# A change to a kernel

A Trainium2 kernel in raw Bass. Each change is traced through the code before it is run; then its result is given, and at the end why.

## The inputs

From the reference program:

~~~python
D_MODEL = 1024
BATCH = 1
SEQ = 256
DEPTH = 2
N_MIXERS = 3
Q_BLOCK = 128
ROPE_THETA = 500000.0
EPS = 1e-6
MAX_POS_OFFSET = 4096
SB_HEADS = 8
SB_HEAD_DIM = D_MODEL // SB_HEADS
MLA_HEADS = 8
MLA_Q_LORA = 256
MLA_KV_LORA = 128
MLA_NOPE_DIM = 128
MLA_ROPE_DIM = 64
MLA_V_DIM = D_MODEL // MLA_HEADS
DSA_HEADS = 8
DSA_KV_HEADS = 2
DSA_HEAD_DIM = 128
DSA_ROT_DIM = DSA_HEAD_DIM // 4
IDX_HEADS = 8
IDX_DIM = 64
IDX_ROT_DIM = IDX_DIM // 4
DSA_TOPK_MAX = 256
DSA_IN_WIDTH = (DSA_HEADS * DSA_HEAD_DIM + 2 * DSA_KV_HEADS * DSA_HEAD_DIM
                + IDX_HEADS * IDX_DIM + IDX_DIM + IDX_HEADS)
D_FF = 2816
N_EXPERTS = 8
TOP_K = 2
D_FF_EXPERT = 1408
kernel_name = 'hybrid_sb_mla_dsa_moe_adaln'
_drawn_inputs = setup_inputs
def setup_inputs(seed: int = 0) -> dict:
    key = jax.random.key(seed)
    keys = iter(jax.random.split(key, 40))
    def nrm(shape, scale):
        return jax.random.normal(next(keys), shape, jnp.float32) * scale
    def gain(shape):
        return 1.0 + nrm(shape, 0.02)
    d = D_MODEL
    n_a, n_b, n_c = _n_layers_of(N_MIXERS, 0), _n_layers_of(N_MIXERS, 1), _n_layers_of(N_MIXERS, 2)
    n_dense, n_moe = _n_layers_of(2, 0), _n_layers_of(2, 1)
    x = nrm((BATCH, SEQ, d), 1.0)
    c = nrm((BATCH, d), 1.0)
    offset = jax.random.randint(next(keys), (BATCH, 1), 0, MAX_POS_OFFSET, dtype=jnp.int32)
    positions = offset + jnp.arange(SEQ, dtype=jnp.int32)[None, :]
    return {
        'x': x,
        'c': c,
        'positions': positions,
        'ada_w': nrm((DEPTH, d, 6 * d), 0.5 * d ** -0.5),
        'ada_b': nrm((DEPTH, 6 * d), 0.02),
        'norm_g': gain((DEPTH, 4, d)),
        'sb_w_in': nrm((n_a, d, 3 * SB_HEADS * SB_HEAD_DIM), d ** -0.5),
        'sb_w_out': nrm((n_a, SB_HEADS * SB_HEAD_DIM, d), (SB_HEADS * SB_HEAD_DIM) ** -0.5),
        'mla_w_in': nrm((n_b, d, MLA_Q_LORA + MLA_KV_LORA + MLA_ROPE_DIM), d ** -0.5),
        'mla_g_q': gain((n_b, MLA_Q_LORA)),
        'mla_w_q_up': nrm((n_b, MLA_Q_LORA, MLA_HEADS * (MLA_NOPE_DIM + MLA_ROPE_DIM)), MLA_Q_LORA ** -0.5),
        'mla_g_kv': gain((n_b, MLA_KV_LORA)),
        'mla_w_kv_up': nrm((n_b, MLA_KV_LORA, MLA_HEADS * (MLA_NOPE_DIM + MLA_V_DIM)), MLA_KV_LORA ** -0.5),
        'mla_w_out': nrm((n_b, MLA_HEADS * MLA_V_DIM, d), (MLA_HEADS * MLA_V_DIM) ** -0.5),
        'dsa_w_in': nrm((n_c, d, DSA_IN_WIDTH), d ** -0.5),
        'dsa_g_kidx': gain((n_c, IDX_DIM)),
        'dsa_w_out': nrm((n_c, DSA_HEADS * DSA_HEAD_DIM, d), (DSA_HEADS * DSA_HEAD_DIM) ** -0.5),
        'ffn_w_gu': nrm((n_dense, d, 2 * D_FF), d ** -0.5),
        'ffn_w_down': nrm((n_dense, D_FF, d), D_FF ** -0.5),
        'moe_w_router': nrm((n_moe, d, N_EXPERTS), d ** -0.5),
        'moe_b_router': nrm((n_moe, N_EXPERTS), 0.01),
        'moe_w_gu': nrm((n_moe, N_EXPERTS, d, 2 * D_FF_EXPERT), d ** -0.5),
        'moe_w_down': nrm((n_moe, N_EXPERTS, D_FF_EXPERT, d), D_FF_EXPERT ** -0.5),
    }
def setup_inputs(seed=0):
    import zlib
    import numpy as np
    out = dict(_drawn_inputs(seed))
    spreads = {}
    factors = {'mla_g_q': 5.632, 'mla_g_kv': 3.383, 'moe_b_router': 3.139}
    for name, (base, spread) in spreads.items():
        noise = np.random.default_rng([zlib.crc32(name.encode()), seed]).standard_normal(out[name].shape)
        drawn = base * np.exp(spread * noise) if base else spread * noise
        out[name] = __import__('jax').numpy.asarray(drawn.astype(out[name].dtype))
    for name, factor in factors.items():
        out[name] = (out[name] * factor).astype(out[name].dtype)
    return out
~~~

## The kernel

This version passes the check below. Parts that the changes do not touch are left out, as marked.

~~~python
from contextlib import ExitStack
import concourse.bass as bass
from concourse import mybir
F32 = mybir.dt.float32
F32R = mybir.dt.float32r
I32 = mybir.dt.int32
ALU = mybir.AluOpType
ACT = mybir.ActivationFunctionType
AX = mybir.AxisListType
P = 128
T = 256
TC = T // P
D = 1024
DC = D // P
# ... lines 15 to 21 left out
HR = ROPE // 2
# ... lines 23 to 28 left out
EW = (4, 4, 3)
# ... lines 30 to 45 left out
NROWS = 21
def trunk(nc, x_d, c_d, pos_d, ada_w, ada_b, norm_g, sb_w_in, sb_w_out, mla_w_in, mla_g_q, mla_w_q_up,
# ... lines 48 to 94 left out
    no_of = {m: n for n, m in weight_no.items()}
# ... lines 96 to 109 left out
        at = (a * EFC + f0[g]) * 512
# ... lines 111 to 119 left out
    with ctx:
        cursor = [(nc.sbuf_base + 63) // 32 * 32]
        def sb(name, shape, dt=F32, at=None):
            if at is None:
                at = cursor[0]
                cursor[0] += (4 * piece_elems(shape[1:]) + 31) // 32 * 32
            return nc.alloc_sbuf_tensor_at(name, shape, dt, offset=at)
# ... lines 127 to 131 left out
        xhat = sb("xhat", [P, TC, D])
# ... lines 133 to 137 left out
        ident = sb("ident", [P, P])
# ... lines 139 to 141 left out
        before = sb("before", [P, P])
        turn_half = sb("turn_half", [P, P])
        cols = sb("cols", [P, DC, NROWS])
# ... lines 145 to 153 left out
        rstd = sb("rstd", [P, 8, TC])
# ... lines 155 to 162 left out
        trig = sb("trig", [P, 2, TC, 4, HR])
# ... lines 164 to 182 left out
        blank = sb("blank", [P, D])
# ... lines 184 to 194 left out
        base = cursor[0]
# ... lines 196 to 205 left out
        neg_one_r = sb("neg_one_r", [P, P], F32R, at=base + 37376)
        gT_hi = sb("gT_hi", [P, FC, T], F32R, at=base)
# ... lines 208 to 214 stand in the diff
        qra = sb("qra", [P, 4, T], at=base + 15360)
        qrT = sb("qrT", [P, 4, T], at=base + 19456)
# ... lines 217 to 263 left out
        NB = 3
# ... lines 265 to 269 left out
        ps = ctx.enter_context(nc.psum_tensor("ps", [P, 8, 512], F32))
        def sem(name):
            return ctx.enter_context(nc.semaphore(name))
        landed = [sem(f"landed{r}") for r in range(R)]
        s_x, s_rows, s_small, s_out = sem("s_x"), sem("s_rows"), sem("s_small"), sem("s_out")
        freed = sem("freed")
        hi_done = sem("hi_done")
# ... lines 277 to 289 left out
        gate_mm, gate_ok, bias_in = sem("gate_mm"), sem("gate_ok"), sem("bias_in")
        s_gain = [sem(f"s_gain{w}") for w in range(2)]
# ... lines 292 to 298 stand in the diff
        ev_qkv, v_c0 = sem("ev_qkv"), sem("v_c0")
        z_mm, ln_ok, sp_ok, sphi, splo = sem("z_mm"), sem("ln_ok"), sem("sp_ok"), sem("sphi"), sem("splo")
# ... lines 301 to 305 left out
        trig_a, trig_ok = sem("trig_a"), sem("trig_ok")
        trig_mm, trigT_ok = sem("trig_mm"), sem("trigT_ok")
# ... lines 308 to 321 left out
        s_blank = sem("s_blank")
# ... lines 323 to 351 left out
        def paired_piece(n, third, q):
# ... lines 353 to 355 left out
            half = slice(512 * (q // 4), 512 * (q // 4) + 512)
# ... lines 357 to 367 left out
        def _(sp):
# ... lines 369 to 373 left out
            for n, (_, _, src, shape) in enumerate(stream):
                if n >= R:
                    sp.wait_ge(freed, n - R + 1)
# ... lines 377 to 384 left out
            for rows_d in (x_rows, y_rows):
                sp.dma_start(rows_d.rearrange("(p v) n -> p v n", p=P),
                             blank[:, :].unsqueeze(1).broadcast_to([P, VISITS + 1, D])).then_inc(s_blank, 16)
            def visit_experts(lo, hi):
                with sp.Fori(lo, hi) as i:
                    for k in range(NK):
                        sp.wait_ge(freed, N0 + k - R + 1 + NK * i)
                        src, shape = expert_piece(i - lo, k)
# ... lines 393 to 399 left out
        def _(pool):
            pool.memset(ones[:, :], 1.0).then_inc(consts, 1)
            pool.memset(neg_one[:, :], -1.0).then_inc(consts, 1)
            pool.memset(blank[:, :], 0.0).then_inc(consts, 1)
            pool.memset(turn_half[:, :], 0.0).then_inc(consts, 1)
            pool.memset(ident[:, :], 0.0).then_inc(consts, 1)
# ... lines 406 to 409 left out
            pool.affine_select(out=ident[:, :], in_=ident[:, :], compare_op=ALU.not_equal, fill=1.0, base=0,
# ... lines 411 to 424 left out
            def gate_bias(n):
                l, w = gates[n]
                seg = 3 * w + 2
                pool.wait_ge(freed, ada_no[(l, seg // 2, DC - 1)] + 1)
# ... lines 429 to 443 left out
            pool.wait_ge(s_blank, 32)
            pool.wait_ge(xhat_done, TC * 4)
            pool.wait_ge(row_ok, 1)
            for r in range(2):
                for c in range(TC):
                    n = TC * r + c
                    pool.indirect_dma_start(x_rows, bass.IndirectOffsetOnAxis(ap=row_in[:, n:n + 1], axis=0),
                                            xhat[:, c, :], None).then_inc(s_rows_x, 16)
# ... lines 452 to 473 left out
        def _(act):
# ... lines 475 to 481 left out
            def hi(m):
# ... lines 483 to 493 left out
                act.activation(split_of(m)[0][:, 0:cols_n], ring[n % R][:, 0:cols_n], ACT.Copy).then_inc(hi_done, 1)
# ... lines 495 to 561 left out
            def copy_later_rows():
                for b in range(2):
                    act.wait_ge(tr_done, 3 + b)
                    act.activation(t32[:, 4 + 2 * b:6 + 2 * b, :].rearrange("p k t -> p (k t)"), ps[:, 6 + b, :], ACT.Copy)\
                        .then_inc(x47_ok, 1)
            def modulated_hi(v, b0=0, first_half=True, second_half=True):
# ... lines 568 to 578 left out
                def upper(k0, k1):
                    act.activation(hT_hi[:, k0:k1, :], t32[:, k0:k1, :], ACT.Copy).then_inc(hThi, 1)
# ... lines 581 to 609 left out
            def head_hi(g):
                act.wait_ge(pv_mm, g + 1)
                act.activation(hT_hi[:, 4 * g:4 * g + 4, :].rearrange("p h t -> p (h t)"),
                               ps[:, 2 * g:2 * g + 2, :].rearrange("p b n -> p (b n)"), ACT.Copy).then_inc(oT_hi, 1)
# ... lines 614 to 616 left out
            act.activation(cond[:, :], cols[:, :, COND_ROW], ACT.Silu).then_inc(cond_ok, 1)
# ... lines 618 to 624 left out
            for c in range(TC):
                act.wait_ge(rstd_done, c + 1)
                act.activation(xhat[:, c, :], x[:, c, :], ACT.Copy, scale=rstd[:, 0, c:c + 1]).then_inc(xhat_done, 1)
# ... lines 628 to 646 left out
            def stick_upper(g):
                act.wait_ge(z_mm, 2)
                act.wait_ge(sp_ok, g + 1)
                act.activation(stick_hi[g][:, :, :], stick[g][:, :, :], ACT.Copy).then_inc(sphi, 1)
# ... lines 651 to 655 left out
            for g in range(4):
# ... lines 657 to 660 left out
                for b in range(2):
                    act.activation(qkT[:, h + 2 * b:h + 2 * b + 2, s * T:(s + 1) * T],
                                   ps[:, 2 * g + b, :].rearrange("p (a t) -> p a t", a=2), ACT.Copy,
                                   scale=(float(P) ** -0.5 if s == 0 else 1.0)).then_inc(ev_qkv, 1)
                if g == 2:
                    act.wait_ge(trig_a, 1)
                    for r in range(4):
                        ins = act.activation(trig[:, :, :, r, :], ang[:, :, :, :], ACT.Sin)
                    ins.then_inc(trig_ok, 1)
# ... lines 670 to 688 left out
            warm(ACT.Sqrt)
            early_squares(0, 1, 4, M + 3, junk)
            hi(M + 5)
# ... lines 692 to 697 stand in the diff
                act.activation(gT_hi[:, 2 * j:2 * j + 2, :], hid[j % 2][:, :, :], ACT.Copy).then_inc(gThi, 1)
            for j in range(FG):
                hi(M + 2 * j + 2)
# ... lines 701 to 713 left out
            hi(M + FG)
            warm(ACT.Sqrt)
# ... lines 716 to 723 stand in the diff
            act.activation(cT_hi[:, 0:2, :], cT[:, 0:2, :], ACT.Copy).then_inc(cThi, 1)
            act.activation(sq[:, 0:2, :].rearrange("p k t -> p (k t)"), ps[:, 0, :], ACT.Square).then_inc(sq_ok, 1)
            act.wait_ge(used, M + 2)
            act.activation(sq[:, 2, :], ps[:, 1, 0:T], ACT.Square).then_inc(sq_ok, 1)
            act.activation(kra[:, :], ps[:, 1, T:2 * T], ACT.Copy).then_inc(kra_ok, 1)
            hi(M + 3)
            act.wait_ge(qr_up, 1)
            for b in range(2):
                ins = act.activation(qra[:, 2 * b:2 * b + 2, :].rearrange("p k t -> p (k t)"), ps[:, 2 + b, :], ACT.Copy)
# ... lines 733 to 738 left out
            act.activation(cT_hi[:, 2, :], cT[:, 2, :], ACT.Copy).then_inc(cThi, 1)
            def bank_of_q(b):
# ... lines 741 to 744 left out
                act.activation(qnT[:, 2 * b:2 * b + 2, :].rearrange("p k t -> p (k t)"), ps[:, 4 + b, :], ACT.Copy)\
# ... lines 746 to 749 left out
            for j in range(2):
                act.wait_ge(k_up_mm, j + 1)
                act.activation(knT[:, 2 * j:2 * j + 2, :].rearrange("p k t -> p (k t)"), ps[:, 1 - j, :], ACT.Copy)\
                    .then_inc(kT_a, 1)
            for c in range(TC):
                act.wait_ge(v_mm, 2 * c + 1)
                act.activation(vm[:, c, 0:512], ps[:, 4 + 2 * c, :], ACT.Copy).then_inc(v_a, 1)
# ... lines 757 to 768 left out
            def turned(u):
                act.wait_ge(pT_mm, u + 1)
                g, a = divmod(2 * u, 4)
                act.activation(prob[g][:, a:a + 2, :, :].rearrange("p h b n -> p h (b n)"),
                               ps[:, 2 * u:2 * u + 2, 0:3 * P], ACT.Copy).then_inc(pT_a, 1)
            def pair_hi(u):
                act.wait_ge(pv_mm, 2 + u + 1)
                act.activation(hT_hi[:, 2 * u:2 * u + 2, :], ps[:, 2 * u:2 * u + 2, 0:T], ACT.Copy).then_inc(oT_hi, 1)
# ... lines 777 to 787 left out
            def x_turned(c):
                act.wait_ge(xr_mm, 2 * c + 1)
                act.activation(xT32[:, c, 0:4, :].rearrange("p k n -> p (k n)"), ps[:, 2 * c, :], ACT.Copy)\
                    .then_inc(xr_a, 1)
            def ehi(i, k, uses=None):
                wait_expert_piece(act, i, k)
                act.wait_ge(used, M0 + max(k - NB + 1, 0) + NK * i if uses is None else uses)
                n_c = piece_elems(expert_piece(0, k % NK)[1])
                act.activation(m_hi[k % NB][:, 0:n_c], ring[(N0 + k) % R][:, 0:n_c], ACT.Copy).then_inc(hi_done, 1)
# ... lines 797 to 809 left out
            act.activation(rstd[:, 5, 1:2], ssq[:, 5, 1:2], ACT.Sqrt, scale=1.0 / D, bias=base_a[:, 1, 1:2]).then_inc(root_done, 1)
# ... lines 811 to 814 left out
            for c in range(TC):
                act.wait_ge(rstd_done, TC * 6 + c + 1)
                act.activation(xhat[:, c, :], x[:, c, :], ACT.Copy, scale=rstd[:, 6, c:c + 1]).then_inc(xhat_done, 1)
# ... lines 818 to 822 left out
            def x_first(b):
# ... lines 824 to 833 left out
                act.activation(xe_hi[:, 4 * b:4 * b + 4, :], xe32[:, 4 * b:4 * b + 4, :], ACT.Copy).then_inc(e_xhi, 1)
            def x_half(n, b):
# ... lines 836 to 842 left out
                act.activation(xe_hi[:, 4 * b:4 * b + 4, :], xe32[:, 4 * b:4 * b + 4, :], ACT.Copy).then_inc(e_xhi, 1)
            def y_out(n):
                act.wait_ge(used, n)
                act.activation(ysb[:, :].rearrange("p (a b) -> p a b", a=2), ps[:, 6:8, :], ACT.Copy).then_inc(e_y, 1)
# ... lines 847 to 853 left out
            def visit_hi(i, more):
# ... lines 855 to 859 left out
                def eg_hi(j):
                    act.wait_ge(e_hidT, EG * i + j + 1)
                    act.activation(eT_hi[:, f0[j]:f0[j] + EW[j], :].rearrange("p a b -> p (a b)"),
                                   ps[:, 2 * j, 0:gw[j]], ACT.Copy).then_inc(e_ghi, 1)
# ... lines 864 to 882 left out
            def term(c, r):
# ... lines 884 to 888 left out
                act.activation(dst, y_of[:, r, c, :], ACT.Copy, scale=wt[:, r, c:c + 1]).then_inc(macc_a, 1)
            def last_upper(a):
                act.activation(yl_hi[:, a * 512:(a + 1) * 512], ps[:, 6 + a, :], ACT.Copy).then_inc(ylhi, 1)
# ... lines 892 to 895 left out
            act.activation(eT_hi[:, f0[EG - 1]:EFC, :].rearrange("p a b -> p (a b)"),
                           ps[:, 2 * EG - 2, 0:gw[EG - 1]], ACT.Copy).then_inc(e_ghi, 1)
            act.wait_ge(sel_mm, 1)
            act.activation(selT[:, :], ps[:, 1, 0:T], ACT.Copy).then_inc(selT_ok, 1)
# ... lines 900 to 919 left out
            for c in range(TC):
# ... lines 921 to 925 left out
                act.activation(rstd[:, 7, c:c + 1], ssq[:, 7, c:c + 1], ACT.Sqrt, scale=1.0 / D, bias=base_a[:, 0, c:c + 1])\
                    .then_inc(root_done, 1)
            for c in range(TC):
                for h in range(2):
                    act.wait_ge(out_half, 2 * c + h + 1)
                    half = slice(512 * h, 512 * h + 512)
# ... lines 932 to 934 left out
        def _(dve):
            link = chain(dve, dve_step)
            pieces = [0]
            def lo(m):
                n = no_of[m]
                assert n == pieces[0], (n, pieces)
                pieces[0] += 1
                dve.wait_ge(hi_done, m + 1)
                cols_n = piece_elems(stream[n][3])
                dve.tensor_tensor(split_of(m)[1][:, 0:cols_n], ring[n % R][:, 0:cols_n],
                                  split_of(m)[0][:, 0:cols_n].bitcast(F32), ALU.subtract).then_inc(freed, 1)
            def ada(count):
                for _ in range(count):
# ... lines 948 to 956 left out
                    if k == 0:
                        dve.tensor_scalar(dst, ring[n % R][:, :], cond[:, 0:1], None, ALU.mult).then_inc(freed, 1)
                    else:
                        dve.wait_ge(freed, n)
                        dve.scalar_tensor_tensor(dst, ring[n % R][:, :], cond[:, k:k + 1], dst, ALU.mult,
                                                 ALU.add).then_inc(freed, 1)
            pairs = [0]
            def ada_pair():
# ... lines 965 to 970 left out
                for a in range(2):
# ... lines 972 to 974 left out
                    else:
                        if a == 0:
                            dve.wait_ge(freed, n)
# ... lines 978 to 980 left out
                    ins.then_inc(freed if a else ada_half, 1)
                    pairs[0] += 1 - a
            def inverse_root(u, c):
                dve.wait_ge(root_done, TC * u + c + 1)
                dve.reciprocal(rstd[:, u, c:c + 1], rstd[:, u, c:c + 1]).then_inc(rstd_done, 1)
            def rms(u, c):
                inverse_root(u, c)
                dve.wait_ge(rstd_done, TC * u + c + 1)
            def normalise(u, halves=range(TC)):
                for c in halves:
# ... lines 991 to 996 stand in the diff
                    if v == 0 and k >= 4:
                        dve.wait_ge(x47_ok, 2)
# ... lines 999 to 1003 left out
                def lower(n, k0, k1):
                    dve.wait_ge(hThi, h_before[v] + n + 1)
                    dve.tensor_tensor(hT_lo[:, k0:k1, :], t32[:, k0:k1, :], hT_hi[:, k0:k1, :].bitcast(F32),
# ... lines 1007 to 1022 left out
            def mod_shift(v, b, at=0):
                l, w = divmod(v, 2)
                dve.wait_ge(mod_mm, mod_no[v, 0])
                dve.tensor_tensor(shift[:, v, :], ps[:, b, at:at + DC], cols[:, :, bias_row(l, 3 * w)], ALU.add)\
                    .then_inc(mod_ok, 1)
            def mod_scale(v, b, at=0):
                l, w = divmod(v, 2)
                dve.wait_ge(mod_mm, mod_no[v, 1])
                link(dve.tensor_tensor(scale[:, v, :], ps[:, b, at + DC:at + 2 * DC], cols[:, :, bias_row(l, 3 * w + 1)],
                                       ALU.add))
                dve.scalar_tensor_tensor(scale[:, v, :], scale[:, v, :], 1.0, cols[:, :, 12 + 4 * l + 2 * w],
# ... lines 1034 to 1045 left out
            def down_residual():
                def gated_bank(c, h):
                    half = slice(512 * h, 512 * h + 512)
                    dve.tensor_tensor(xhat[:, c, half], ps[:, 4 + 2 * c + h, :], gate[1][:, half], ALU.mult)\
                        .then_inc(gated_d, 1)
                def join(c):
                    rms(3, c)
                    dve.wait_ge(gated_d, 2 * c + 2)
                    dve.scalar_tensor_tensor(x[:, c, :], xhat[:, c, :], rstd[:, 3, c:c + 1], x[:, c, :], ALU.mult,
# ... lines 1055 to 1067 left out
            def gated(i, q, c, h, b0, w):
# ... lines 1069 to 1072 left out
                half = slice(512 * h, 512 * h + 512)
                dve.tensor_tensor(xhat[:, c, half], ps[:, b0 + 2 * c + h, :], gate[w][:, half], ALU.mult).then_inc(gated_ok, 1)
            def settle(i, n, q, c):
                rms(q, c)
                dve.wait_ge(gated_ok, 4 * i + TC + c + 1)
                dve.scalar_tensor_tensor(x[:, c, :], xhat[:, c, :], rstd[:, q, c:c + 1], x[:, c, :], ALU.mult,
# ... lines 1079 to 1096 left out
            dve.tensor_copy(ident_r[:, :], ident[:, :])
# ... lines 1098 to 1102 left out
            dve.tensor_copy(cols[:, :, :], ps[:, 1, 0:DC * NROWS].rearrange("p (k r) -> p k r", k=DC)).then_inc(cols_ok, 1)
            dve.wait_ge(cond_ok, 1)
            def mod_half(a, sums):
                part = slice(4 * a, 4 * a + 4)
                dve.wait_ge(mod_mm, mod_no[0, 2 * a + 1])
                dve.tensor_tensor(shift[:, 0, part], sums[0], cols[:, part, bias_row(0, 0)], ALU.add).then_inc(mod_ok, 1)
                link(dve.tensor_tensor(scale[:, 0, part], sums[1], cols[:, part, bias_row(0, 1)], ALU.add))
                dve.scalar_tensor_tensor(scale[:, 0, part], scale[:, 0, part], 1.0, cols[:, part, 12], ALU.add, ALU.mult)\
# ... lines 1111 to 1120 left out
            dve.wait_ge(freed, 3)
            dve.scalar_tensor_tensor(dst, piece[:, 0], cond[:, 6:7], dst, ALU.mult, ALU.add).then_inc(acc_ok, 1)
            lo(0)
            mod_half(0, [ps[:, 3 * s, 0:4 * P:P] for s in range(2)])
            assert stream[pieces[0]][1] == (0, 0, 3)
            dve.memset(warm_out[:, 15:16], 0.0).then_inc(freed, 1)
# ... lines 1127 to 1129 left out
            lo(1)
            ada_pair()
            lo(2)
            ada_pair()
            ada_pair()
            lo(3)
# ... lines 1136 to 1138 left out
            lo(4)
# ... lines 1140 to 1175 left out
            for m in range(5, 10):
                lo(m)
# ... lines 1178 to 1186 left out
            lo(10)
# ... lines 1188 to 1192 left out
            lo(11)
            ada(1)
            M = first["sb_out"]
            lo(M)
# ... lines 1197 to 1200 left out
            lo(M + 1)
            ada(1)
            head_lo(1)
            lo(M + 2)
            lo(M + 3)
# ... lines 1206 to 1213 stand in the diff
            def g_lo(j):
                dve.wait_ge(gThi, j + 1)
                dve.tensor_tensor(gT_lo[:, 2 * j:2 * j + 2, :], hid[j % 2][:, :, :],
                                  gT_hi[:, 2 * j:2 * j + 2, :].bitcast(F32), ALU.subtract).then_inc(gTlo, 1)
            for j in range(FG):
                lo(M + 2 * j + 2)
# ... lines 1220 to 1222 left out
                lo(M + 2 * j + 3)
# ... lines 1224 to 1231 left out
            lo(M + 2)
            g_lo(FG - 1)
            ada(1)
            for d in range(3, FG):
                lo(M + d)
                if d < 8:
                    ada(1)
                if d == 4:
                    mod_shift(3, 2)
# ... lines 1241 to 1248 stand in the diff
            lo(M + 2)
            dve.wait_ge(lat_q, 1)
# ... lines 1251 to 1258 left out
            for n in range(2):
                half = slice(ROPE * n, ROPE * (n + 1))
                ins = dve.tensor_tensor(krT[half, n, :], kra[half, :], trigT[half, 0, :], ALU.mult)
            ins.then_inc(kr_ok, 1)
            lo(M + 3)
# ... lines 1264 to 1269 left out
            cos, sin = (trigT[:, n, :].unsqueeze(1).broadcast_to([P, 4, T]) for n in range(2))
            dve.wait_ge(kr_mm, 1)
            dve.wait_ge(cT_ok, 2)
            dve.tensor_tensor(kt[:, :], ps[:, 1, 0:T], trigT[:, 1, :], ALU.mult).then_inc(kr_read, 1)
            dve.wait_ge(cThi, 2)
            dve.tensor_tensor(cT_lo[:, 2, :], cT[:, 2, :], cT_hi[:, 2, :].bitcast(F32), ALU.subtract).then_inc(cTlo, 1)
            lo(M + 4)
# ... lines 1277 to 1283 left out
            for n in range(2):
                half = slice(ROPE * n, ROPE * (n + 1))
# ... lines 1286 to 1295 left out
            lo(M)
# ... lines 1297 to 1328 left out
            def pair_lo(u):
                dve.wait_ge(oT_hi, 2 + u + 1)
# ... lines 1331 to 1337 stand in the diff
            turned(0)
            row_scale(1)
            row_max(3)
            turned(1)
            row_scale(2)
# ... lines 1343 to 1348 stand in the diff
                                      ALU.mult).then_inc(mod_r, 1)
            lo(M + 2)
            lo(M + 3)
# ... lines 1352 to 1354 left out
            def gated_bank(c, h):
                half = slice(512 * h, 512 * h + 512)
                dve.tensor_tensor(xhat[:, c, half], ps[:, 2 * c + h, :], gate[0][:, half], ALU.mult).then_inc(gated_ok, 1)
# ... lines 1358 to 1361 left out
            rms(5, 0)
            dve.wait_ge(gated_ok, 6)
            dve.scalar_tensor_tensor(x[:, 0, :], xhat[:, 0, :], rstd[:, 5, 0:1], x[:, 0, :], ALU.mult, ALU.add).then_inc(x_done, 1)
# ... lines 1365 to 1368 left out
            rms(5, 1)
            dve.wait_ge(gated_ok, 8)
            dve.scalar_tensor_tensor(x[:, 1, :], xhat[:, 1, :], rstd[:, 5, 1:2], x[:, 1, :], ALU.mult, ALU.add).then_inc(x_done, 1)
# ... lines 1372 to 1374 left out
            def elo(i, k):
                dve.wait_ge(hi_done, M0 + k + 1 + NK * i)
                n_c = piece_elems(expert_piece(0, k % NK)[1])
                dve.tensor_tensor(m_lo[k % NB][:, 0:n_c], ring[(N0 + k) % R][:, 0:n_c],
                                  m_hi[k % NB][:, 0:n_c].bitcast(F32), ALU.subtract).then_inc(freed, 1)
            for c in range(TC):
                rms(6, c)
            dve.wait_ge(lg_mm, 1)
            dve.wait_ge(bias_ok, 1)
            for c in range(TC):
                ins = dve.scalar_tensor_tensor(lg[:, c, :], ps[:, 0, c * LW:c * LW + E], rstd[:, 6, c:c + 1], lg_add[:, :],
# ... lines 1386 to 1496 left out
            def joined(a, c):
                half = slice(512 * a, 512 * a + 512)
# ... lines 1499 to 1505 left out
            def gained(a, c):
                half = slice(512 * a, 512 * a + 512)
                dve.wait_ge(comb_ok, TC * a + c + 1)
                dve.tensor_tensor(xhat[:, c, half], macc[:, c, half], gate[1][:, half], ALU.mult).then_inc(gated_ok, 1)
# ... lines 1510 to 1528 left out
            for c in range(TC):
                rms(7, c)
                dve.wait_ge(gated_ok, 8 + TC + c + 1)
                for h in range(2):
                    half = slice(512 * h, 512 * h + 512)
                    dve.scalar_tensor_tensor(x[:, c, half], xhat[:, c, half], rstd[:, 7, c:c + 1], x[:, c, half], ALU.mult,
# ... lines 1535 to 1537 left out
        def _(pe):
            def three(out, a_hi, a_lo, b_hi, b_lo, start, stop):
                pe.matmul(out, a_hi, b_lo, start=start, stop=False)
                pe.matmul(out, a_hi, b_hi, start=False, stop=False)
# ... lines 1542 to 1548 stand in the diff
                for c in range(TC):
# ... lines 1550 to 1556 stand in the diff
                        if signal_bank is not None and (c, c0) != (TC - 1, groups[-1][0]):
                            ins.then_inc(signal_bank, 1)
                    if signal_c0 is not None and c == 0:
                        ins.then_inc(signal_c0, 1)
                ins.then_inc(used, 1)
            def half_product(m, g, c, k0, upper_first, done):
                bh, bl = (w[:, :].rearrange("p (k n) -> p k n", k=4) for w in split_of(m))
                o = ps[:, 2 * c + g, :]
                if upper_first:
                    pe.wait_ge(hi_done, m + 1)
                    for k in range(4):
                        pe.matmul(o, hT_hi[:, k0 + k, c * P:(c + 1) * P], bh[:, k, :], start=False, stop=False)
                        pe.matmul(o, hT_lo[:, k0 + k, c * P:(c + 1) * P], bh[:, k, :], start=False, stop=False)
                pe.wait_ge(freed, no_of[m] + 1)
                for k in range(4):
                    if upper_first:
                        ins = pe.matmul(o, hT_hi[:, k0 + k, c * P:(c + 1) * P], bl[:, k, :], start=False, stop=k == 3)
                    else:
                        ins = three(o, hT_hi[:, k0 + k, c * P:(c + 1) * P], hT_lo[:, k0 + k, c * P:(c + 1) * P], bh[:, k, :],
                                    bl[:, k, :], False, k == 3)
                if done is not None:
                    ins.then_inc(done, 1)
            def product_T(m, k0, b0, begin, end, v=None, half_way=None, by_k=False, behind_third=None):
                bh, bl = (w[:, :].rearrange("p (k n) -> p k n", k=4) for w in split_of(m))
                def at(f):
                    return ps[:, b0 + f // 2, (f % 2) * T:(f % 2 + 1) * T]
                def both_upper(f, k):
                    return pe.matmul(at(f), bh[:, k, f * P:(f + 1) * P], hT_hi[:, k0 + k, :],
                                     start=(begin and k == 0 and f % 2 == 0), stop=False, skip_group_check=True)
                def rows_lower(f, k, stop):
                    return pe.matmul(at(f), bh[:, k, f * P:(f + 1) * P], hT_lo[:, k0 + k, :], start=False, stop=stop,
                                     skip_group_check=True)
# ... lines 1589 to 1598 stand in the diff
                        pe.wait_ge(hThi, n)
                        for f in range(4):
                            both_upper(f, k)
                        if k == 0:
                            pe.wait_ge(freed, no_of[m] + 1)
# ... lines 1604 to 1606 left out
                        for f in range(4):
                            ins = rows_lower(f, k, end and k == 3 and f % 2 == 1)
                else:
# ... lines 1610 to 1622 stand in the diff
                            for k in range(4):
                                ins = weights_lower(f, k, False)
                        else:
                            for k in range(4):
                                both_upper(f, k)
                                rows_lower(f, k, False)
                                ins = weights_lower(f, k, end and k == 3 and f % 2 == 1)
                        if f == 1 and half_way is not None:
                            ins.then_inc(half_way, 1)
                ins.then_inc(used, 1)
            def keep_clock(n, b=7):
                for _ in range(n):
                    pe.matmul(ps[:, b, 0:P], ones[:, :], ones[:, :], start=True, stop=True)
            def transpose_xhat(v, b0=0, between=None):
# ... lines 1637 to 1644 stand in the diff
                                               xhat[:, c, k * P:(k + 1) * P], ident[:, :])
                        if c + 1 == TC:
                            ins.then_inc(tr_done, 1)
# ... lines 1648 to 1655 left out
            def gate_spread(n, b0, parts=range(2)):
                s = 3 * gates[n][1] + 2
                pe.wait_ge(bias_in, 16 * (n + 1))
                for a in parts:
                    ins = pe.matmul(ps[:, b0 + a, :], ones[:, :], acc[:, s * D + a * 512:s * D + (a + 1) * 512],
                                    start=True, stop=True)
                if a == 1:
                    ins.then_inc(gate_mm, 1)
            def ada_ready(l, thirds):
                pe.wait_ge(freed, ada_no[(l, thirds, DC - 1)] + 1)
# ... lines 1666 to 1670 left out
            for k in range(DC):
                ins = pe.transpose(ps[:, 1, k * NROWS:(k + 1) * NROWS], rows[0:NROWS, k * P:(k + 1) * P],
                                   ident[0:NROWS, 0:NROWS])
            ins.then_inc(rowsT, 1)
            pe.wait_ge(freed, 1)
            keep_clock(8, 2)
            transpose_xhat(0, 4)
            keep_clock(9, 2)
# ... lines 1679 to 1692 left out
            keep_clock(8, 2)
# ... lines 1694 to 1701 left out
            for m, (g, h) in enumerate(QKV_ORDER[0:8]):
# ... lines 1703 to 1706 left out
                if m == 1:
# ... lines 1708 to 1710 left out
                    pe.transpose(ps[:, 7, HR:HR + 3], lat_rows[0:3, :], ident[0:3, 0:3]).then_inc(freqT, 1)
# ... lines 1712 to 1726 left out
            def tails(g):
                pe.wait_ge(splo, g + 1)
                for part in (stick_hi[g], stick_lo[g]):
# ... lines 1730 to 1735 left out
                    ins = pe.matmul(ps[:, 3 * g + 2, :], neg_ge_r[:, :], part[:, 2, :], start=False,
                                    stop=part is stick_lo[g], skip_group_check=True)
# ... lines 1738 to 1780 left out
            gate_spread(0, 0)
            product(M + 3, 4, [(0, 512, bank(5, 2))], hT_hi, hT_lo, False, True, c0_done)
            pe.wait_ge(gate_ok, 1)
            pe.wait_ge(freed, ada_no[0, 2, 3] + 1)
            mod_columns(1, 0, (0,), width=P)
            keep_clock(2, 1)
# ... lines 1787 to 1797 stand in the diff
                    product_T(M + 2 * j + h, 4 * h, 2 * (j % 2), h == 0, h == 1, 1 if j == 0 else None)
            M = first["down"]
# ... lines 1800 to 1807 left out
                product(M + d, 2 * d, halves, gT_hi, gT_lo, d == 0, d == FG - 1, signal_bank=bank_done if d == FG - 1 else None)
            ada_ready(1, 2)
# ... lines 1810 to 1828 stand in the diff
            def latents_up(o, n, width, f, ks, begin):
                w_h, w_l = (w[n % 2][:, :].rearrange("p (k n) -> p k n", k=1) for w in (w_hi, w_lo))
                for k, row in enumerate(ks):
                    w = slice(k * width + f * P, k * width + (f + 1) * P)
                    pe.matmul(o, w_h[:, 0, w], cT_hi[:, row, :], start=begin and k == 0, stop=False, skip_group_check=True)
# ... lines 1834 to 1839 left out
            def q_up(u):
                pe.wait_ge(freed, no_of[M + 2 + u] + 1)
# ... lines 1842 to 1868 left out
            n = no_of[M + 4]
            pe.wait_ge(freed, n + 1)
# ... lines 1871 to 1882 left out
            for c in range(TC):
                for a in range(2):
                    w = slice(1024 + a * 512, 1024 + (a + 1) * 512)
# ... lines 1886 to 1900 left out
            def turn_prob(u):
                pe.wait_ge(prob_ok, u + 1)
                for h in (2 * u, 2 * u + 1):
                    for b in range(3):
                        ins = pe.transpose(ps[:, h, b * P:(b + 1) * P], prob[h // 4][:, h % 4, b, :], ident[:, :])
# ... lines 1906 to 1987 left out
            pe.wait_ge(xhat_done, TC * 4)
# ... lines 1989 to 2017 left out
            def visit(i, more):
                def gate_up(k):
                    pe.wait_ge(hi_done, M0 + k + 1 + NK * i)
                    j, q = divmod(k, 4)
                    bh, bl = (m[k % NB][:, 0:4 * gw[j]].rearrange("p (k s n) -> p k s n", k=2, s=2)
# ... lines 2023 to 2035 left out
                    pe.wait_ge(freed, N0 + k + 1 + NK * i)
# ... lines 2037 to 2041 left out
                def down(a, g):
                    k = NG + EG * a + g
                    pe.wait_ge(hi_done, M0 + k + 1 + NK * i)
                    bh, bl = (m[k % NB][:, 0:EW[g] * 512].rearrange("p (k n) -> p k n", k=EW[g]) for m in (m_hi, m_lo))
# ... lines 2046 to 2050 left out
                    pe.wait_ge(freed, N0 + k + 1 + NK * i)
# ... lines 2052 to 2087 left out
            def placed(a):
                pe.wait_ge(selT_ok, 1)
                for y, ready in ((yl_hi, ylhi), (yl_lo, yllo)):
                    pe.wait_ge(ready, a + 1)
# ... lines 2092 to 2154 left out
~~~

## The check

Each version is built for the chip and then run in the instruction-level simulator with its race detector on. The run must end, and the outputs must be finite and agree with the reference within bounds. A version can fail by a data race, a semaphore race, a deadlock, NaN or inf, wrong values, a read of memory that it has not written, or a refusal by the build. The simulator fills memory that was never written with NaN and refuses most reads of bytes that still belong to an earlier tile.

## Change 1, to the kernel above

~~~diff
--- before.py
+++ after.py
@@ -208,7 +208,7 @@
         gT_lo = sb("gT_lo", [P, FC, T], F32R, at=base + 22528)
         hid = [sb(f"hid{b}", [P, 2, T], at=xhat_at + 2048 * b) for b in range(2)]
         sq = sb("sq", [P, 3, T], at=base)
-        trigT = sb("trigT", [P, 2, T], at=base + 4096)
+        trigT = trig[:, :, :, :, :].rearrange("p n c r f -> p n (c r f)")
         cT = sb("cT", [P, 3, T], at=base + 6144)
         cT_hi = sb("cT_hi", [P, 3, T], F32R, at=base + 9216)
         cT_lo = sb("cT_lo", [P, 3, T], F32R, at=base + 12288)
@@ -292,7 +292,7 @@
         ss_done, root_done, eps_ok = sem("ss_done"), sem("root_done"), sem("eps_ok")
         rstd_done = sem("rstd_done")
         x_done = sem("x_done")
-        xhat_done = sem("xhat_done")
+        xhat_done, xhat_half = sem("xhat_done"), sem("xhat_half")
         tr_done = sem("tr_done")
         t_done, t_act, hThi, hTlo = sem("t_done"), sem("t_act"), sem("hThi"), sem("hTlo")
         kr_read, qr_read, e_x01, macc_a = sem("kr_read"), sem("qr_read"), sem("e_x01"), sem("macc_a")
@@ -692,6 +692,8 @@
             late_squares(0, 1, 4, M + 3, junk)
             new_squares(2, 0, junk)
             modulated_hi(1, 4)
+            act.wait_ge(trig_mm, 1)
+            act.activation(trigT[:, :, :], ps[:, 3, :].rearrange("p (n t) -> p n t", n=2), ACT.Copy).then_inc(trigT_ok, 1)
             M = first["gu"]
             def g_hi(j):
                 act.wait_ge(hid_ok, j + 1)
@@ -716,8 +718,6 @@
             hi(M + FG + 1)
             down_squares(M + FG - 1)
             M = first["mla_in"]
-            act.wait_ge(trig_mm, 1)
-            act.activation(trigT[:, :, :].rearrange("p s t -> p (s t)"), ps[:, 1, :], ACT.Copy).then_inc(trigT_ok, 1)
             modulated_hi(2, 4)
             hi(M + 2)
             act.wait_ge(cT_ok, 1)
@@ -991,6 +991,11 @@
                     rms(u, c)
                     dve.tensor_scalar(xhat[:, c, :], x[:, c, :], rstd[:, u, c:c + 1], None, ALU.mult)\
                         .then_inc(xhat_done, 1)
+            def normalise_by_columns(u, c):
+                rms(u, c)
+                for cols, ready in ((slice(0, 512), xhat_half), (slice(512, D), xhat_done)):
+                    dve.tensor_scalar(xhat[:, c, cols], x[:, c, cols], rstd[:, u, c:c + 1], None, ALU.mult)\
+                        .then_inc(ready, 1)
             def modulated(v, b0=0, first_half=True, second_half=True):
                 def modulate(k):
                     dve.wait_ge(tr_done, 4 * v + k // 2 + 1)
@@ -1206,8 +1211,9 @@
             lo(M + 4)
             gate_rows(0, 0)
             gated_residual(0, 0, 1, 4, 0)
-            normalise(2)
+            normalise(2, (0,))
             mod_cols(1, 0)
+            normalise_by_columns(2, 1)
             modulated(1, 4)
             lo(M + 5)
             M = first["gu"]
@@ -1241,8 +1247,9 @@
             M = first["mla_in"]
             lo(M)
             down_residual()
-            normalise(4)
+            normalise(4, (0,))
             mod_cols(2, 0)
+            normalise_by_columns(4, 1)
             modulated(2, 4)
             lo(M + 1)
             gate_rows(2, 2)
@@ -1331,7 +1338,6 @@
                 dve.tensor_tensor(hT_lo[:, 2 * u:2 * u + 2, :], ps[:, 2 * u:2 * u + 2, 0:T],
                                   hT_hi[:, 2 * u:2 * u + 2, :].bitcast(F32), ALU.subtract).then_inc(oT_lo, 1)
             row_max(0)
-            lo(M + 1)
             row_max(1)
             row_scale(0)
             row_max(2)
@@ -1343,6 +1349,8 @@
             row_scale(3)
             for u in range(4):
                 pair_lo(u)
+                if u == 2:
+                    lo(M + 1)
                 if u == 0:
                     mod_scale(3, 1, 480)
                     dve.tensor_tensor(wr_mod[:, :, :], wr[:, :, :], scale[:, 3, :].unsqueeze(2).broadcast_to([P, DC, E]),
@@ -1542,7 +1550,7 @@
                 return pe.matmul(out, a_lo, b_hi, start=False, stop=stop)
             def product(m, k0, groups, a_hi, a_lo, begin, end, signal_c0=None, second_half=None, signal_bank=None):
                 n = no_of[m]
-                pe.wait_ge(freed, n + 1)
+                pe.wait_ge(hi_done, m + 1)
                 shape = stream[n][3]
                 kc, width = shape[0], piece_elems(shape[1:])
                 bh, bl = (w[:, 0:kc * width].rearrange("p (k n) -> p k n", k=kc) for w in split_of(m))
@@ -1550,7 +1558,17 @@
                     if c == 1 and second_half is not None:
                         pe.wait_ge(*second_half)
                     for c0, cn, out in groups:
-                        for k in range(kc):
+                        first_group = c == 0 and c0 == groups[0][0]
+                        for k in range(kc if first_group else 0):
+                            a = slice(c * P, (c + 1) * P)
+                            pe.matmul(out(c), a_hi[:, k0 + k, a], bh[:, k, c0:c0 + cn], start=begin and k == 0, stop=False)
+                            pe.matmul(out(c), a_lo[:, k0 + k, a], bh[:, k, c0:c0 + cn], start=False, stop=False)
+                        if first_group:
+                            pe.wait_ge(freed, n + 1)
+                            for k in range(kc):
+                                ins = pe.matmul(out(c), a_hi[:, k0 + k, c * P:(c + 1) * P], bl[:, k, c0:c0 + cn],
+                                                start=False, stop=end and k == kc - 1)
+                        for k in range(0 if first_group else kc):
                             ins = three(out(c), a_hi[:, k0 + k, c * P:(c + 1) * P], a_lo[:, k0 + k, c * P:(c + 1) * P],
                                         bh[:, k, c0:c0 + cn], bl[:, k, c0:c0 + cn],
                                         begin and k == 0, end and k == kc - 1)
@@ -1589,10 +1607,7 @@
                 def weights_lower(f, k, stop):
                     return pe.matmul(at(f), bl[:, k, f * P:(f + 1) * P], hT_hi[:, k0 + k, :], start=False, stop=stop,
                                      skip_group_check=True)
-                if v is not None:
-                    pe.wait_ge(hi_done, m + 1)
-                else:
-                    pe.wait_ge(freed, no_of[m] + 1)
+                pe.wait_ge(hi_done, m + 1)
                 if v is not None and (k0 == 0 or by_k):
                     for k in range(4):
                         n = h_before[v] + (k + 1 if k0 == 0 else 5 + k if v == 0 else 5 + k // 2)
@@ -1610,13 +1625,13 @@
                     for f in range(4):
                         if f == 3 and behind_third is not None:
                             behind_third()
-                        if v is not None and f == 0:
+                        if f == 0:
                             for k in range(4):
-                                if k % 2 == 0:
+                                if v is not None and k % 2 == 0:
                                     pe.wait_ge(hThi, h_before[v] + 5 + k // 2)
                                 both_upper(f, k)
                             for k in range(4):
-                                if k % 2 == 0:
+                                if v is not None and k % 2 == 0:
                                     pe.wait_ge(hTlo, h_before[v] + 5 + k // 2)
                                 rows_lower(f, k, False)
                             pe.wait_ge(freed, no_of[m] + 1)
@@ -1637,8 +1652,13 @@
                 for c in range(TC):
                     if c and between is not None:
                         keep_clock(*between)
-                    pe.wait_ge(xhat_done, TC * v + c + 1)
+                    if v and c:
+                        pe.wait_ge(xhat_half, v)
+                    else:
+                        pe.wait_ge(xhat_done, TC * v + c + 1)
                     for b in range(4):
+                        if v and c and b == 2:
+                            pe.wait_ge(xhat_done, TC * v + c + 1)
                         for a in range(2):
                             k = 2 * b + a
                             ins = pe.transpose(ps[:, b0 + b, a * T + c * P:a * T + (c + 1) * P],
@@ -1787,11 +1807,19 @@
             mod_columns(1, 0, (1,), width=P)
             keep_clock(1, 1)
             transpose_xhat(1, 4, (1, 1))
-            keep_clock(5, 1)
+            pe.wait_ge(trig_ok, 1)
+            for n in range(2):
+                for c in range(TC):
+                    ins = pe.matmul(ps[:, 3, (TC * n + c) * P:(TC * n + c + 1) * P],
+                                    trig[:, n, c, :, :].rearrange("p r f -> p (r f)"), ident[:, :],
+                                    start=True, stop=True)
+            ins.then_inc(trig_mm, 1)
             M = first["gu"]
             for j in range(FG):
                 if j >= 2:
                     pe.wait_ge(hid_ok, j - 1)
+                if j == 1:
+                    pe.wait_ge(trigT_ok, 1)
                 if j == 5:
                     gate_spread(1, 4)
                 for h in range(2):
@@ -1810,19 +1838,11 @@
             pe.wait_ge(hid_ok, FG)
             pe.wait_ge(mod_ok, mod_no[3, 0])
             mod_columns(2, 0, (0,), width=P)
-            gate_spread(2, 2)
-            pe.wait_ge(trig_ok, 1)
-            for n in range(2):
-                for c in range(TC):
-                    ins = pe.matmul(ps[:, 1, (TC * n + c) * P:(TC * n + c + 1) * P],
-                                    trig[:, n, c, :, :].rearrange("p r f -> p (r f)"), ident[:, :],
-                                    start=True, stop=True)
-            ins.then_inc(trig_mm, 1)
+            gate_spread(2, 2, (0,))
             mod_columns(2, 0, (1,), width=P)
             transpose_xhat(2, 4)
+            gate_spread(2, 2, (1,))
             pe.wait_ge(mod_ok, mod_no[2, 1])
-            keep_clock(4, 0)
-            pe.wait_ge(trigT_ok, 1)
             M = first["mla_in"]
             for h in range(2):
                 product_T(M + h, 4 * h, 0, h == 0, h == 1, v=2, half_way=lat_q if h == 1 else None)
~~~

### Trace

1. The hunks in order.
 - `trigT` becomes a view of `trig`; the buffer at base+4096 goes away.
 - A semaphore `xhat_half` is added.
 - ACT copies the turned trig from PSUM bank 3 after `modulated_hi(1, 4)`, instead of from bank 1 at mla_in.
 - DVE gains `normalise_by_columns`, used for c=1 of norms 2 and 4, with `mod_cols` ahead of it.
 - `lo(M + 1)` in mla_out moves behind `pair_lo(2)`.
 - `product` and `product_T` begin on `hi_done` and wait for `freed` later.
 - `transpose_xhat` waits in halves.
 - PE turns trig into bank 3 before the gate/up products, splits `gate_spread(2, 2)` and drops `keep_clock` calls.

2. View. `trig` is [P, 2, TC=2, 4, HR=32] (ROPE/2, with ROPE 64), 512 contiguous values. Grouping c, r, f gives [P, 2, 256], the old shape. Writers under the new name: `act.activation(trigT[:, :, :], ps[:, 3, :]...)`, 512 values, all written. Could the copy overwrite trig while PE still reads it? ACT waits `trig_mm` 1, attached to the last of four matmuls, and the Trainium skill's TensorE page says matmuls complete in program order. The Sin writes precede through `trig_ok`. The overwrite is ordered. The view keeps partition slices legal, as in `trigT[half, 0, :]`.

3. Bank 3. Earlier readers are `head_hi(1)` and DVE's `head_lo(1)` on banks 2 and 3. PE has already waited for `xhat_done` 4 in `transpose_xhat(1, 4)`, which DVE raises after `head_lo(1)`, and that follows `oT_hi`. Next writer: `product_T` with b0 = 2*(j%2); j=0 uses banks 0 and 1, j=1 uses 2 and 3. `if j == 1: pe.wait_ge(trigT_ok, 1)` stands before it. Can that wait hang? ACT's copy needs `modulated_hi(1, 4)`, which needs DVE's modulate, which needs the transposes; all precede j=0 on PE, and j=0's pieces gu 0 and 1 are the earlier `hi(M + 4)` and `hi(M + 5)`. No cycle.

4. Readers of `trigT` at mla time: DVE's `kra` product comes after `dve.wait_ge(lat_q, 1)`. PE signals `lat_q` long after passing `trigT_ok` at j=1, so the removed PE wait before mla_in loses nothing here. Bank 1, which the old trig used, is next written by mla_in; its last readers were j=10's hid operations, covered by `pe.wait_ge(hid_ok, FG)`.

5. Column halves. For v=1, c=1 the first `tensor_scalar` writes columns 0..511 and raises `xhat_half` to 1; the second raises `xhat_done` to 4. PE's b=0, 1 read k=0..3, columns 0..511, after `xhat_half >= 1`; b=2 waits `xhat_done >= 4`. For v=2 the values are 2 and 6. v=0 keeps 1 and 2. The local name `cols` hides the outer tensor only inside that function, which does not read it.

6. `mod_cols(1, 0)` now runs before norm 2's c=1. It waits for PE's `mod_columns(1, 0, (1,))`, which PE issues directly after part 0 and `keep_clock(2, 1)`, ahead of any xhat wait. For v=2, PE issues `mod_columns(2, 0, (1,))` before `transpose_xhat(2, 4)`; its inputs do not need xhat either. Does c=0's transpose, now early, write banks 4-7 while c=1's bank is still being read? `normalise(4, (0,))` stands after all of `down_residual()`, whose joins need both squares, so the ACT and DVE reads of banks 4-7 are over. `gated_residual` stands in the same place for v=1.

7. `gate_spread(2, 2, (0,))` ends with a=0 and raises nothing; `(1,)` writes bank 3 and raises `gate_mm` once. DVE's `gate_rows(2, 2)` comes after `modulated(2, 4)`, and both halves exist when `gate_mm` arrives. Mla_in products write banks 0 and 1 after `mod_ok`, clear of these. Bank 0's sums survive, since only banks 2 to 7 are written in between.

8. `product` arithmetic. First group, kc=4: eight upper matmuls with start only at k=0, then the freed wait, then four with `bl`, the last carrying stop. The other groups run `three`. `ins` is always set; the sum has the same terms. `product_T` without v: f=0 does both_upper, rows_lower, freed wait, weights_lower with stop False; f=1 shares the bank and supplies stop. The bank's start remains the first matmul of f=0.

9. Does the weaker entry wait expose DVE work that freed used to cover? PE is in order and has waited for the previous piece's freed, so only DVE work between `lo(m-1)` and `lo(m)` is exposed. For sb_out, `head_lo(1)` stands between `lo(M + 1)` and `lo(M + 2)`, and piece M+2 would read `hT_lo` 4..7. PE's `oT_lo` waits would be in lines 1738 to 1780, left out. `head_lo(0)` itself cannot be placed from the printed lines. For gate/up, `hid_ok >= j-1` covers bank reuse. For down, `g_lo(FG - 1)` precedes `lo(M + 3)` through `lo(M + 10)`, so piece d=10 has it through earlier freed waits. QKV's freq transpose in bank 7 precedes group 3 by several pieces, so a lag of one piece should not reach it, though its reader is not printed.

10. `lo(M + 1)` in mla_out: the order of pieces is unchanged, as no other `lo` lies between. It runs after `pair_lo(2)`, which needs `pv_mm` 5. A hang would need PE to wait for this freed before the attention products of pair 2. Those lines, 1906 to 1987, are left out. The half products write banks 0-3 while pairs 2 and 3 lie in banks 4-7, so the banks permit either order and do not decide it.

11. Weighing. No printed line leads to a failure. The riskiest printed access is ACT writing over `trig` through `trigT`; `act.wait_ge(trig_mm, 1)` closes it, and `trigT_ok` at j=1 closes bank 3. Two points rest on hidden lines: the `oT_lo` wait before sb_out piece M+2 (a race if absent) and PE's order around mla_out piece M+1 (a hang if inverted). The forecast is a pass, with those two as residual risk.

Verdict before the run: it passes the check (chance of passing: 77 in 100).

### Result

The version passed the check.

## Why change 1 passed

A near version deadlocked:

~~~text
DeadlockException: Deadlock detected!
simulate(): machine quiescent with 11 timeline(s) still parked — deadlock:
  Core 0: ACT waits for SP, SP waits for DVE, DVE waits for ACT.
  The program has branches, so an instruction said to be still to come may never run.
  Core 0: ACT is stuck at I-1065 (Activation, kernel.py:697): s_blank (Sem231) is 0 and must be >= 32. SP I-409 (DMACopy, kernel.py:386) would add 16, but comes 66 instructions after I-281, where SP is stuck; 1 more instruction would add to it.
[cut]
~~~

From that version to this one (the hunks that bear on the fault; 5 others are left out):

~~~diff
--- before.py
+++ after.py
@@ -209,5 +209,5 @@
         hid = [sb(f"hid{b}", [P, 2, T], at=xhat_at + 2048 * b) for b in range(2)]
         sq = sb("sq", [P, 3, T], at=base)
-        trigT = blank[:, 0:2 * T].rearrange("p (s t) -> p s t", s=2)
+        trigT = trig[:, :, :, :, :].rearrange("p n c r f -> p n (c r f)")
         cT = sb("cT", [P, 3, T], at=base + 6144)
         cT_hi = sb("cT_hi", [P, 3, T], F32R, at=base + 9216)
@@ -694,6 +694,5 @@
             modulated_hi(1, 4)
             act.wait_ge(trig_mm, 1)
-            act.wait_ge(s_blank, 32)
-            act.activation(blank[:, 0:2 * T], ps[:, 3, :], ACT.Copy).then_inc(trigT_ok, 1)
+            act.activation(trigT[:, :, :], ps[:, 3, :].rearrange("p (n t) -> p n t", n=2), ACT.Copy).then_inc(trigT_ok, 1)
             M = first["gu"]
             def g_hi(j):
~~~

The easiest place to break was the new home of the turned table. It must be a buffer that is free when ACT copies bank 3, just before the gate/up pieces. Here `trigT` is a view of `trig` with 2·2·4·32 = 512 values, and its last readers are PE's four matmuls. `act.wait_ge(trig_mm, 1)` follows the last of them, and `if j == 1: pe.wait_ge(trigT_ok, 1)` keeps bank 3 until the copy has read it. By the Trainium skill's TensorE page, matmuls complete in program order.

The near version put `trigT` in `blank`, which SP's two DMAs must first read, so ACT needed `act.wait_ge(s_blank, 32)`. SP issues those DMAs only after the whole weight stream, whose loop holds `sp.wait_ge(freed, n - R + 1)`. `freed` comes largely from DVE's `lo`, which waits for ACT's `hi_done`.

The message shows the ring: ACT waits for SP, SP for DVE, DVE for ACT. `s_blank` is 0, and I-409 stands 66 instructions behind I-281, where SP is stuck; likely that is a `freed` wait, which the printed part of the message does not name. The deciding rule comes from the code: queue order on SP puts both increments behind work that ACT itself must feed. Using `trig` adds no wait on SP.

On a chip. No chip run of this version is shown, and a pass in the simulator leaves that open.

The trace in hindsight. The forecast was right. Steps 2 and 3 decided it: the overwrite of `trig` waits only on PE through `trig_mm`, and PE reaches that point without needing the copy, so no ring forms. Steps 9 and 10 rested on left-out lines: the `oT_lo` wait before sb_out piece M+2, and PE's order around mla_out piece M+1. The pass settles both for the simulator: no race and no hang arose there. The trace did not look at how late SP issues the `blank` DMAs, and this version does not need it.

To carry over. When a buffer is moved onto bytes that another queue must first read, find where that queue issues the read. If it stands behind waits that need work which the engine that would now wait issues only after that wait, as the `blank` DMAs do behind `freed`, the wait closes a ring.
